# Column-sum kernel: start-up load, tail reduction on the vector engine, PSUM placement and output path reworked

A Trainium2 kernel in Tile, reviewed for correctness before it was run.

## The reference

~~~python
import numpy as np
def setup_inputs():
    batch, seq, dim = 32, 1024, 2048
    return {
        "grad_output": np.random.randn(batch, seq, dim).astype(np.float32),
    }
def reference(grad_output: np.ndarray) -> np.ndarray:
    return np.sum(grad_output, axis=(0, 1)).astype(np.float32)
import numpy as _np_drawn
_drawn = setup_inputs
def setup_inputs():
    _np_drawn.random.seed(23049383)
    return _drawn()
~~~

## The kernel before

This version passed the check below.

~~~python
from contextlib import ExitStack
import concourse.bass as bass
import concourse.tile as tile
from concourse import bass_utils, mybir
from concourse._compat import with_exitstack
P = 128
SLOTS = 3
TILE = 8
TILES = 30
WIDE = 4
DIRECT = 13
LAST = (1, 1)
LOOPS = 9
LANES = 4
FILLER = 256
LEFT = ((0, 512, 1), (512, 512, 2), (1024, 512, 3))
RIGHT = ((1536, 256, 0), (1792, 256, 1))
@with_exitstack
def kernel_body(
    ctx: ExitStack,
    tc: tile.TileContext,
    grad_output: bass.AP,
    out: bass.AP,
):
    nc = tc.nc
    fp32 = mybir.dt.float32
    D = out.shape[-1]
    flat = grad_output.rearrange("b s d -> (b s) d")
    R = flat.shape[0]
    assert (1 + TILE * TILES + DIRECT + sum(LAST)) * P == R
    assert TILES == SLOTS * (LOOPS + 1) and (DIRECT - 1) % LANES == 0
    const_pool = ctx.enter_context(tc.tile_pool(name="const", bufs=1))
    psum_pool = ctx.enter_context(tc.tile_pool(name="psum", bufs=1, space=bass.MemoryType.PSUM))
    ring = const_pool.tile([P, SLOTS * TILE * D], fp32)
    head = const_pool.tile([P, D], fp32)
    ones = const_pool.tile([P, 1], fp32)
    warm = const_pool.tile([1, 1], fp32)
    res = head[0:1, :]
    psum = psum_pool.tile([P, 6 * 512], fp32)
    one, vec, end, used, mm, cp, done = (
        tc.alloc_semaphore(n) for n in ("one", "vec", "end", "used", "mm", "cp", "done")
    )
    head_in = tc.alloc_semaphore("head")
    slot_in = [tc.alloc_semaphore(f"slot{s}") for s in range(SLOTS)]
    row_in = [tc.alloc_semaphore(f"row{j}") for j in range(LANES + 1)]
    last_in = [tc.alloc_semaphore(f"last{i}") for i in range(2 * len(LAST))]
    def rows(at, m):
        return ring[:, at * D : (at + m) * D]
    at_row = 0
    loads = []
    def load(m, dst, lane, after=None, first=None, lo=0, hi=D):
        nonlocal at_row
        if first is None:
            first = at_row
            at_row += P * m
        src = flat[first : first + P * m].rearrange("(p m) d -> p m d", p=P)[:, :, lo:hi]
        loads.append((dst.rearrange("p (m d) -> p m d", m=m), src, lane, after))
    load(1, head[:], head_in)
    for k in range(TILES):
        s = k % SLOTS
        load(TILE, rows(s * TILE, TILE), slot_in[s], (vec, k - 2) if k >= SLOTS else None)
    load(1, rows(LANES, 1), row_in[LANES], (vec, TILES - 2))
    for i in range(DIRECT - 1):
        j = i % LANES
        load(1, rows(j, 1), row_in[j], (used, i - LANES + 1) if i >= LANES else (vec, TILES - 2))
    cut = RIGHT[0][0]
    final = []
    at = (SLOTS * TILE - WIDE) * D
    for lo, hi, pieces in ((0, cut, LEFT), (cut, D, RIGHT)):
        first = at_row
        for m in LAST:
            lane = last_in[len(final)]
            n = m * (hi - lo)
            load(m, ring[:, at : at + n], lane, (end, 1), first, lo, hi)
            final.append((at, m, lo, hi, pieces, lane))
            first += P * m
            at += n
    def issue(dst, src, lane, after):
        dma = nc.sync.dma_start(out=dst, in_=src)
        if after is not None:
            dma._wait_ge(*after)
        dma.then_inc(lane, 16)
    section = tc.tile_critical(no_gpsimd_drain=True)
    section.__enter__()
    for x in loads:
        issue(*x)
    nc.gpsimd.memset(ones[:], 1.0).then_inc(one, 1)
    def take(engine, lane):
        engine.wait_ge(lane, 16).then_inc(lane, -16)
    def vadd(at, other, n):
        return nc.vector.tensor_add(out=rows(at, n), in0=rows(at, n), in1=other)
    def settle():
        nc.vector.drain(fusable=False)
    def fold(at, n):
        return vadd(at, rows(at + n, n), n)
    def tile_sum(s):
        at, before = s * TILE, (s - 1) % SLOTS * TILE
        take(nc.vector, slot_in[s])
        settle()
        vadd(at, rows(before, WIDE), WIDE).then_inc(vec, 1)
        settle()
        return fold(at, WIDE)
    take(nc.vector, slot_in[0])
    fold(0, WIDE)
    nc.vector.wait_ge(head_in, 16)
    settle()
    vadd(0, head[:], 1)
    with nc.vector.Fori(0, LOOPS):
        for s in (1, 2, 0):
            tile_sum(s)
    tile_sum(1)
    tile_sum(2).then_inc(end, 1)
    at = (SLOTS - 1) * TILE
    settle()
    fold(at, 2)
    settle()
    fold(at, 1).then_inc(end, 1)
    sums = {}
    for b, (lo, n, g) in enumerate(LEFT + RIGHT):
        sums[lo] = psum[32 * g : 32 * g + 1, 512 * b : 512 * b + n]
    ready = {}
    def add(at, pieces, base=0, wait=None, used=None, start=False, stop=False):
        for lo, n, g in pieces:
            x = at + lo - base
            mat = nc.tensor.matmul(sums[lo], lhsT=ones[:], rhs=ring[:, x : x + n], start=start, stop=stop)
            if wait is not None:
                mat._wait_ge(*wait)
                wait = None
            if stop:
                mat.then_inc(mm, 1)
                ready[lo] = len(ready) + 1
        if used is not None:
            mat.then_inc(used, 1)
    nc.tensor.wait_ge(one, 1)
    add(LANES * D, LEFT + RIGHT, wait=(row_in[LANES], 16), start=True)
    with nc.tensor.Fori(0, (DIRECT - 1) // LANES):
        for j in range(LANES):
            take(nc.tensor, row_in[j])
            if FILLER:
                nc.tensor.matmul(
                    psum[0:1, 5 * 512 : 5 * 512 + FILLER], lhsT=ones[:], rhs=ring[:, j * D : j * D + FILLER], start=True, stop=True
                )
            add(j * D, LEFT + RIGHT, used=used)
    add((SLOTS - 1) * TILE * D, LEFT + RIGHT, wait=(end, 2))
    for f, (at, m, lo, hi, pieces, lane) in enumerate(final):
        for j in range(m):
            stop = f % len(LAST) == len(LAST) - 1 and j == m - 1
            add(at + j * (hi - lo), pieces, lo, wait=None if j else (lane, 16), stop=stop)
    nc.scalar.copy(out=warm[:], in_=ones[0:1, :])._wait_ge(one, 1)
    for k, (lo, n, g) in enumerate(LEFT + RIGHT):
        copy = nc.vector.tensor_copy if k % 2 else nc.scalar.copy
        copy(out=res[:, lo : lo + n], in_=sums[lo])._wait_ge(mm, ready[lo]).then_inc(cp, 1)
    nc.sync.dma_start(out=out[None, :], in_=res)._wait_ge(cp, len(ready)).then_inc(done, 16)
    section.__exit__(None, None, None)
    with tc.tile_critical(no_gpsimd_drain=True):
        nc.sync.wait_ge(done, 16)
_INS = ['grad_output']
_OUTS = [((2048,), 'float32')]
def kernel(**inputs):
    import numpy as _np
    import concourse.bacc as _bacc
    import concourse.tile as _tile
    from concourse import mybir as _mybir
    from concourse.bass_utils import run_bass_kernel_spmd as _run
    nc = _bacc.Bacc("TRN2", target_bir_lowering=False, num_devices=1)
    arrays, args = {}, []
    for name in _INS:
        a = _np.ascontiguousarray(inputs[name])
        if a.dtype.kind in "iu":
            a = a.astype(_np.int64)
        arrays[f"in_{name}_dram"] = a
        args.append(nc.dram_tensor(f"in_{name}_dram", a.shape, _mybir.dt.from_np(a.dtype), kind="ExternalInput").ap())
    for i, (shape, dtype) in enumerate(_OUTS):
        dt = _mybir.dt.from_np(_np.dtype(dtype))
        args.append(nc.dram_tensor(f"out_{i}_dram", shape, dt, kind="ExternalOutput").ap())
    with _tile.TileContext(nc) as tc:
        kernel_body(tc, *args)
    r = _run(nc, [arrays], core_ids=[0])
    got = tuple(r.results[0][f"out_{i}_dram"] for i in range(len(_OUTS)))
    return got[0]
~~~

## The change

The kernel sums 32768 rows of 2048 floats, folding most rows on the vector engine and handing the rest to ones-matmuls that accumulate in PSUM. This version issues the first row's load before the critical section and shrinks the tail with semaphore-chained folds that narrow each carried height. It also packs the five column pieces into two PSUM banks, one quadrant per piece. Each bank is then evacuated by a single wide copy, scalar for the left and vector for the right, and each half of the result leaves in its own DMA as soon as it is ready.

~~~diff
--- before.py
+++ after.py
@@ -5,17 +5,18 @@
 from concourse._compat import with_exitstack
 P = 128
 SLOTS = 3
 TILE = 8
+FIRST = 4
 TILES = 30
 WIDE = 4
-DIRECT = 13
-LAST = (1, 1)
+SINGLES = 9
+LAST = 2
 LOOPS = 9
 LANES = 4
 FILLER = 256
-LEFT = ((0, 512, 1), (512, 512, 2), (1024, 512, 3))
-RIGHT = ((1536, 256, 0), (1792, 256, 1))
+LEFT = ((0, 512, 0), (512, 512, 1), (1024, 512, 2))
+RIGHT = ((1536, 256, 2), (1792, 256, 3))
 @with_exitstack
 def kernel_body(
     ctx: ExitStack,
     tc: tile.TileContext,
@@ -26,25 +27,23 @@
     fp32 = mybir.dt.float32
     D = out.shape[-1]
     flat = grad_output.rearrange("b s d -> (b s) d")
     R = flat.shape[0]
-    assert (1 + TILE * TILES + DIRECT + sum(LAST)) * P == R
-    assert TILES == SLOTS * (LOOPS + 1) and (DIRECT - 1) % LANES == 0
+    assert (1 + FIRST + TILE * TILES + SINGLES + LAST) * P == R
+    assert TILES == SLOTS * (LOOPS + 1) and SINGLES % LANES == 1
     const_pool = ctx.enter_context(tc.tile_pool(name="const", bufs=1))
     psum_pool = ctx.enter_context(tc.tile_pool(name="psum", bufs=1, space=bass.MemoryType.PSUM))
     ring = const_pool.tile([P, SLOTS * TILE * D], fp32)
     head = const_pool.tile([P, D], fp32)
     ones = const_pool.tile([P, 1], fp32)
     warm = const_pool.tile([1, 1], fp32)
-    res = head[0:1, :]
-    psum = psum_pool.tile([P, 6 * 512], fp32)
-    one, vec, end, used, mm, cp, done = (
-        tc.alloc_semaphore(n) for n in ("one", "vec", "end", "used", "mm", "cp", "done")
-    )
-    head_in = tc.alloc_semaphore("head")
+    seen = const_pool.tile([1, 1], fp32)
+    psum = psum_pool.tile([P, 3 * 512], fp32)
+    names = ("one", "zero", "vec", "step", "used", "mm", "cp", "done")
+    one, zero, vec, step, used, mm, cp, done = (tc.alloc_semaphore(n) for n in names)
     slot_in = [tc.alloc_semaphore(f"slot{s}") for s in range(SLOTS)]
     row_in = [tc.alloc_semaphore(f"row{j}") for j in range(LANES + 1)]
-    last_in = [tc.alloc_semaphore(f"last{i}") for i in range(2 * len(LAST))]
+    last_in = [tc.alloc_semaphore(f"last{i}") for i in range(2 * LAST)]
     def rows(at, m):
         return ring[:, at * D : (at + m) * D]
     at_row = 0
     loads = []
@@ -54,107 +53,124 @@
             first = at_row
             at_row += P * m
         src = flat[first : first + P * m].rearrange("(p m) d -> p m d", p=P)[:, :, lo:hi]
         loads.append((dst.rearrange("p (m d) -> p m d", m=m), src, lane, after))
-    load(1, head[:], head_in)
+    head_load = nc.sync.dma_start(out=head[:], in_=flat[:P]).ins
+    at_row = P
+    load(FIRST, rows(0, FIRST), slot_in[0])
     for k in range(TILES):
-        s = k % SLOTS
-        load(TILE, rows(s * TILE, TILE), slot_in[s], (vec, k - 2) if k >= SLOTS else None)
-    load(1, rows(LANES, 1), row_in[LANES], (vec, TILES - 2))
-    for i in range(DIRECT - 1):
-        j = i % LANES
-        load(1, rows(j, 1), row_in[j], (used, i - LANES + 1) if i >= LANES else (vec, TILES - 2))
+        s = (k + 1) % SLOTS
+        load(TILE, rows(s * TILE, TILE), slot_in[s], (vec, k - 1) if k > 1 else None)
+    free = (vec, TILES - 1)
+    at = TILE
+    single_at = [at + LANES] + [at + j for j in range(LANES)]
+    for i in range(SINGLES):
+        j = 0 if i == 0 else 1 + (i - 1) % LANES
+        load(1, rows(single_at[j], 1), row_in[j], (used, i - LANES) if i > LANES else free)
+    at = (TILE + LANES + 1) * D
+    final = []
     cut = RIGHT[0][0]
-    final = []
-    at = (SLOTS * TILE - WIDE) * D
     for lo, hi, pieces in ((0, cut, LEFT), (cut, D, RIGHT)):
-        first = at_row
-        for m in LAST:
+        for j in range(LAST):
+            n = hi - lo
             lane = last_in[len(final)]
-            n = m * (hi - lo)
-            load(m, ring[:, at : at + n], lane, (end, 1), first, lo, hi)
-            final.append((at, m, lo, hi, pieces, lane))
-            first += P * m
+            load(1, ring[:, at : at + n], lane, free, at_row + j * P, lo, hi)
+            final.append((at, lo, pieces, lane, j == LAST - 1))
             at += n
-    def issue(dst, src, lane, after):
+    nc.vector.tensor_copy(out=seen[:], in_=head[0:1, 0:1])
+    section = tc.tile_critical(no_gpsimd_drain=True)
+    inner = section.__enter__()
+    tc.declare_no_dep(inner, head_load, reason="the vector engine, which alone reads the row, has waited for it")
+    for dst, src, lane, after in loads:
         dma = nc.sync.dma_start(out=dst, in_=src)
         if after is not None:
             dma._wait_ge(*after)
         dma.then_inc(lane, 16)
-    section = tc.tile_critical(no_gpsimd_drain=True)
-    section.__enter__()
-    for x in loads:
-        issue(*x)
     nc.gpsimd.memset(ones[:], 1.0).then_inc(one, 1)
     def take(engine, lane):
         engine.wait_ge(lane, 16).then_inc(lane, -16)
+    def settle():
+        nc.vector.drain(fusable=False)
     def vadd(at, other, n):
         return nc.vector.tensor_add(out=rows(at, n), in0=rows(at, n), in1=other)
-    def settle():
-        nc.vector.drain(fusable=False)
-    def fold(at, n):
-        return vadd(at, rows(at + n, n), n)
-    def tile_sum(s):
-        at, before = s * TILE, (s - 1) % SLOTS * TILE
-        take(nc.vector, slot_in[s])
-        settle()
-        vadd(at, rows(before, WIDE), WIDE).then_inc(vec, 1)
-        settle()
-        return fold(at, WIDE)
+    nc.vector.memset(psum[:, : 2 * 512], 0.0).then_inc(zero, 1)
     take(nc.vector, slot_in[0])
-    fold(0, WIDE)
-    nc.vector.wait_ge(head_in, 16)
-    settle()
     vadd(0, head[:], 1)
     with nc.vector.Fori(0, LOOPS):
         for s in (1, 2, 0):
-            tile_sum(s)
-    tile_sum(1)
-    tile_sum(2).then_inc(end, 1)
-    at = (SLOTS - 1) * TILE
+            at, before = s * TILE, (s - 1) % SLOTS * TILE
+            take(nc.vector, slot_in[s])
+            settle()
+            vadd(at, rows(before, WIDE), WIDE).then_inc(vec, 1)
+            settle()
+            vadd(at, rows(at + WIDE, WIDE), WIDE)
     settle()
-    fold(at, 2)
-    settle()
-    fold(at, 1).then_inc(end, 1)
+    n_vec, n_step = TILES - SLOTS, 0
+    height = WIDE
+    for s, to in ((1, 3), (2, 2), (0, 1)):
+        at, before = s * TILE, (s - 1) % SLOTS * TILE
+        take(nc.vector, slot_in[s])
+        add = vadd(at, rows(before, height), height).then_inc(vec, 1)
+        if n_step:
+            add._wait_ge(step, n_step)
+        n_vec += 1
+        after = (vec, n_vec)
+        height = TILE
+        while height > to:
+            n = min(height // 2, height - to)
+            height -= n
+            vadd(at, rows(at + height, n), n)._wait_ge(*after).then_inc(step, 1)
+            n_step += 1
+            after = (step, n_step)
+    summed = after
     sums = {}
-    for b, (lo, n, g) in enumerate(LEFT + RIGHT):
-        sums[lo] = psum[32 * g : 32 * g + 1, 512 * b : 512 * b + n]
-    ready = {}
-    def add(at, pieces, base=0, wait=None, used=None, start=False, stop=False):
+    for bank, pieces in enumerate((LEFT, RIGHT)):
+        for lo, n, g in pieces:
+            sums[lo] = psum[32 * g : 32 * g + 1, 512 * bank : 512 * bank + n]
+    n_mm = 0
+    def add(at, pieces, base=0, wait=None, start=False, stop=False):
+        nonlocal n_mm
         for lo, n, g in pieces:
             x = at + lo - base
             mat = nc.tensor.matmul(sums[lo], lhsT=ones[:], rhs=ring[:, x : x + n], start=start, stop=stop)
             if wait is not None:
                 mat._wait_ge(*wait)
                 wait = None
             if stop:
                 mat.then_inc(mm, 1)
-                ready[lo] = len(ready) + 1
-        if used is not None:
-            mat.then_inc(used, 1)
+                n_mm += 1
+        return mat
     nc.tensor.wait_ge(one, 1)
-    add(LANES * D, LEFT + RIGHT, wait=(row_in[LANES], 16), start=True)
-    with nc.tensor.Fori(0, (DIRECT - 1) // LANES):
-        for j in range(LANES):
-            take(nc.tensor, row_in[j])
+    nc.tensor.wait_ge(zero, 1)
+    add(single_at[0] * D, LEFT + RIGHT, wait=(row_in[0], 16), start=True)
+    with nc.tensor.Fori(0, (SINGLES - 1) // LANES):
+        for at, lane in zip(single_at[1:], row_in[1:]):
+            take(nc.tensor, lane)
             if FILLER:
                 nc.tensor.matmul(
-                    psum[0:1, 5 * 512 : 5 * 512 + FILLER], lhsT=ones[:], rhs=ring[:, j * D : j * D + FILLER], start=True, stop=True
+                    psum[96:97, 2 * 512 : 2 * 512 + FILLER], lhsT=ones[:], rhs=rows(at, 1)[:, :FILLER], start=True, stop=True
                 )
-            add(j * D, LEFT + RIGHT, used=used)
-    add((SLOTS - 1) * TILE * D, LEFT + RIGHT, wait=(end, 2))
-    for f, (at, m, lo, hi, pieces, lane) in enumerate(final):
-        for j in range(m):
-            stop = f % len(LAST) == len(LAST) - 1 and j == m - 1
-            add(at + j * (hi - lo), pieces, lo, wait=None if j else (lane, 16), stop=stop)
+            add(at * D, LEFT + RIGHT).then_inc(used, 1)
+    add(0, LEFT + RIGHT, wait=summed)
+    for at, lo, pieces, lane, stop in final:
+        add(at, pieces, lo, wait=(lane, 16), stop=stop)
     nc.scalar.copy(out=warm[:], in_=ones[0:1, :])._wait_ge(one, 1)
-    for k, (lo, n, g) in enumerate(LEFT + RIGHT):
-        copy = nc.vector.tensor_copy if k % 2 else nc.scalar.copy
-        copy(out=res[:, lo : lo + n], in_=sums[lo])._wait_ge(mm, ready[lo]).then_inc(cp, 1)
-    nc.sync.dma_start(out=out[None, :], in_=res)._wait_ge(cp, len(ready)).then_inc(done, 16)
+    parts = []
+    at = 2 * TILE * D
+    for bank, (pieces, copy) in enumerate(((LEFT, nc.scalar.copy), (RIGHT, nc.vector.tensor_copy))):
+        n = pieces[0][1]
+        lo, hi = 32 * pieces[0][2], 32 * pieces[-1][2] + 32
+        ready = len(LEFT) if bank == 0 else n_mm
+        res = ring[lo:hi, at : at + n]
+        copy(out=res, in_=psum[lo:hi, 512 * bank : 512 * bank + n])._wait_ge(mm, ready).then_inc(cp, 1)
+        parts.append((pieces[0][0], n, len(pieces), ring[lo:hi:32, at : at + n]))
+        at += n
+    for i, (lo, n, g, res) in enumerate(parts):
+        dst = out[lo : lo + g * n].rearrange("(g n) -> g n", g=g)
+        nc.sync.dma_start(out=dst, in_=res)._wait_ge(cp, i + 1).then_inc(done, 16)
     section.__exit__(None, None, None)
     with tc.tile_critical(no_gpsimd_drain=True):
-        nc.sync.wait_ge(done, 16)
+        nc.sync.wait_ge(done, 32)
 _INS = ['grad_output']
 _OUTS = [((2048,), 'float32')]
 def kernel(**inputs):
     import numpy as _np
~~~

## The check

The check is the build for the chip, then a run in the instruction-level simulator with its race detector on. The run must end, and the outputs must be finite and agree with the reference within bounds. The ways it can end:

A. it passes
B. a data race: two accesses to the same memory (SBUF, PSUM or DRAM) that nothing orders, a PSUM bank conflict among them
C. a semaphore race: a wait that different increments can meet, or an increment or clear that is not ordered with a wait and can change what the wait sees
D. deadlock or hang: instructions wait on each other for ever, whether the build finds the cycle, the simulator stops, or the run times out
E. NaN or inf turns up in an output or on the way
F. wrong values: finite, but they differ from the reference by more than the check allows
G. a read of memory that was never written or still holds another tile's data, or an access out of bounds
H. the build refuses the kernel: no space, an operand or instruction that the hardware rules do not allow, or a check of the builder such as low-precision accumulation
I. the chip stops the program with an error

## The review, before the run

**Row coverage.** 1 + 4 + 240 + 9 + 2 = 256 blocks of 128 rows, which is R. The final halves read blocks 254 and 255, columns 0:1536 and 1536:2048. Safe.

**Ring slots.** Tile k goes to slot (k+1)%3 and waits `(vec, k - 1)`. That increment comes from the add that reads the same slot as `before`, and the slot's own fold was drained earlier. `take` removes 16 before the `vec` increment that permits the next load, so no lane holds two loads. Safe.

**Tail.** The loop gives vec = 27, and the tail adds bring it to 28, 29 and 30.
- Slot 1 folds 8→4→3 (step 2).
- Slot 2 takes three rows and folds 8→4→2 (step 4).
- Slot 0 takes two rows and folds 8→4→2→1 (step 7).

The first tail add stands behind the `settle()` after the loop, every later dependent add waits on `vec` or `step`, and PE waits `summed` = (step, 7) before reading row 0. Safe.

**Singles and last rows.** Rows 8–12 and 13–14 lie in slot 1, which is free at vec 29 (`free`). Reloads wait used 1..4, and two trips of four lanes give 8 increments. SP's queue order blocks nothing PE needs, so there is no cycle.

**PSUM.** LEFT uses bank 0, quadrants 0–2. RIGHT uses bank 1, quadrants 2–3. The filler uses bank 2, quadrant 3. No `start=True` clears another group's bits. The wide copies read partitions the matmuls never write, but the memset of both banks covers them and PE waits `zero`. The scalar copy of bank 0 at mm ≥ 3 can overlap only bank 1 matmuls. All `mm` increments come from PE in order. Safe.

**Result staging.** `res` lies in row 16. Slot 2's last reader is the add that raises vec to 30, and steps 5–7, PE and `mm` follow it. Pieces sit at partitions 0/32/64 and 64/96, so `ring[lo:hi:32, ...]` matches the `(g n)` view. The DMA's partition step is in dim 0.

**Head.** `declare_no_dep` drops the section's edge to `head_load`. What is left is the `seen` copy, if it stays ahead of the section on the vector queue, and the section's entry wait, if `head_load` is scheduled ahead of the section. The two only read `head`, so Tile sees no dependence between them. This is a secondary doubt, as is the builder call itself.

**Output semaphore, the least trusted place.** Both copies carry `._wait_ge(mm, ready).then_inc(cp, 1)`. Bank 0 runs on the scalar engine and bank 1 on the vector engine. The output DMAs wait `._wait_ge(cp, i + 1)`, so the LEFT DMA waits cp ≥ 1 and the RIGHT DMA waits cp ≥ 2.

Value 2 needs both increments and is sound. Value 1 can be reached by either. The scalar copy starts after mm = 3 and the vector copy after mm = 5, but PE's two RIGHT increments depend on nothing the scalar engine does. The Trainium skill's architecture page describes engines as independent streams ordered only through semaphores. If the scalar copy is late, the vector copy raises cp to 1 and the LEFT DMA reads `ring[0:96:32, ...]` before it is written.

The scalar copy would normally win: it gets its start signal earlier, while RIGHT still waits for its own loads. Values would then probably be right, but only timing supports that order. The old code shared `cp` between the same engines but waited for all five increments, which is unambiguous. Splitting the output DMA removed that property. A race detector should report that two unordered increments can satisfy the wait. It might instead report the resulting SBUF race between the scalar write and the DMA read.

`done` is sound: two DMAs add 16 each and the wait is 32.

**Numerics.** The accumulation is fp32 throughout and only the grouping changes. Safe.

Chances: A 9%, B 11%, C 70%, D 1%, E 1%, F 1%, G 2%, H 5%, I 0%.

Forecast: C

## The result

The version failed with a semaphore race.

~~~text
SemaphoreRace: DVE (I-214) increments semaphore 106:cp from 1 to 2 and is not ordered after SP (I-215)'s wait for it >= 1, which can be met by Activation (I-213) (incremented it to 1) and also by this update: on hardware the wait may pass after either.
~~~

## The repair

A later version passed the same check. Against the failing version:

~~~diff
--- before.py
+++ after.py
@@ -38,8 +38,8 @@
     warm = const_pool.tile([1, 1], fp32)
     seen = const_pool.tile([1, 1], fp32)
     psum = psum_pool.tile([P, 3 * 512], fp32)
-    names = ("one", "zero", "vec", "step", "used", "mm", "cp", "done")
-    one, zero, vec, step, used, mm, cp, done = (tc.alloc_semaphore(n) for n in names)
+    names = ("one", "zero", "vec", "step", "used", "mm", "left", "right", "done")
+    one, zero, vec, step, used, mm, left, right, done = (tc.alloc_semaphore(n) for n in names)
     slot_in = [tc.alloc_semaphore(f"slot{s}") for s in range(SLOTS)]
     row_in = [tc.alloc_semaphore(f"row{j}") for j in range(LANES + 1)]
     last_in = [tc.alloc_semaphore(f"last{i}") for i in range(2 * LAST)]
@@ -156,17 +156,17 @@
     nc.scalar.copy(out=warm[:], in_=ones[0:1, :])._wait_ge(one, 1)
     parts = []
     at = 2 * TILE * D
-    for bank, (pieces, copy) in enumerate(((LEFT, nc.scalar.copy), (RIGHT, nc.vector.tensor_copy))):
+    for bank, (pieces, copy, copied) in enumerate(((LEFT, nc.scalar.copy, left), (RIGHT, nc.vector.tensor_copy, right))):
         n = pieces[0][1]
         lo, hi = 32 * pieces[0][2], 32 * pieces[-1][2] + 32
         ready = len(LEFT) if bank == 0 else n_mm
         res = ring[lo:hi, at : at + n]
-        copy(out=res, in_=psum[lo:hi, 512 * bank : 512 * bank + n])._wait_ge(mm, ready).then_inc(cp, 1)
-        parts.append((pieces[0][0], n, len(pieces), ring[lo:hi:32, at : at + n]))
+        copy(out=res, in_=psum[lo:hi, 512 * bank : 512 * bank + n])._wait_ge(mm, ready).then_inc(copied, 1)
+        parts.append((pieces[0][0], n, len(pieces), ring[lo:hi:32, at : at + n], copied))
         at += n
-    for i, (lo, n, g, res) in enumerate(parts):
+    for lo, n, g, res, copied in parts:
         dst = out[lo : lo + g * n].rearrange("(g n) -> g n", g=g)
-        nc.sync.dma_start(out=dst, in_=res)._wait_ge(cp, i + 1).then_inc(done, 16)
+        nc.sync.dma_start(out=dst, in_=res)._wait_ge(copied, 1).then_inc(done, 16)
     section.__exit__(None, None, None)
     with tc.tile_critical(no_gpsimd_drain=True):
         nc.sync.wait_ge(done, 32)
~~~

## Why

**The fault.** The last two Python loops of `kernel_body` share one semaphore, `cp`, between two engines and two waits.

The first loop takes its engine from `((LEFT, nc.scalar.copy), (RIGHT, nc.vector.tensor_copy))`. Each of its two copies ends in `._wait_ge(mm, ready).then_inc(cp, 1)`. The scalar engine therefore adds 1 to `cp`, and the vector engine adds 1 to the same semaphore.

The second loop issues two output DMAs on the SP queue with `._wait_ge(cp, i + 1)`. The LEFT DMA waits for cp ≥ 1 and the RIGHT DMA for cp ≥ 2.

**How the message comes about.** Only one Activation instruction increments `cp`, so I-213 is the copy of LEFT. By the same reasoning DVE's I-214 is the copy of RIGHT. I-215 waits for `>= 1`, so it is the first output DMA, which sends LEFT.

The intended order is this:
- I-213 raises `cp` from 0 to 1.
- I-215's wait passes and the LEFT DMA reads its rows.
- I-214 raises `cp` from 1 to 2, and the RIGHT DMA follows.

In the reported run Activation did make the first increment. Nothing makes that order necessary. I-213 waits for mm ≥ 3 and I-214 for mm ≥ 5, and PE produces both values without waiting for the scalar engine. No wait makes I-214 follow I-213 or I-215. If I-214 finished first, `cp` would be 1 with RIGHT copied and LEFT not, and I-215 would pass. The tool says this: "on hardware the wait may pass after either".

The wait for 2 is sound, because only two increments exist and both must have happened. The version before also shared `cp` between scalar and vector copies, but its single output DMA waited for `len(ready)`, which is 5, the total count. The fault arrived when the output was split into two DMAs and the first was given a partial count.

`mm` is also waited on at a partial count, 3 of 5. All its increments come from PE, in order, with the three LEFT pieces first, so 3 has one meaning. The repaired version keeps that wait and passes.

**The repair.** It replaces `cp` with `left` and `right`. The scalar copy increments `left` and the vector copy `right`, through `.then_inc(copied, 1)`. The semaphore travels in `parts`, and each DMA uses `._wait_ge(copied, 1)`. Each of these two semaphores has one increment and one wait, so a passing wait names the copy that its DMA reads.

This is a cure. LEFT can no longer leave before its copy, and RIGHT no longer waits for LEFT's copy through a count. SP still issues the two DMAs in queue order.

Every changed line belongs to this one substitution: the names, the loop headers, the increment, the tuple and the output DMAs' wait. The folds, PSUM layout, head load and result staging are untouched and pass in the later version.

**What is not settled.** No output of the failing version is shown, so whether its values were right in that run is unknown. How often, if ever, the vector copy would finish first is not run.

## On a chip

It can do harm: if the vector copy finishes before the scalar copy, the LEFT DMA can send the bytes that ring row 16 held before the copy, and some or all of columns 0 to 1535 can come out wrong without an error. This rests on the code and on the Trainium skill's architecture page, which says engines run in parallel and synchronize only through semaphores; no chip run is shown, and the scalar copy's earlier start may hide the fault most of the time.

## The review in hindsight

The review was right in letter and cause. The deciding step was to ask, for each count that is waited for, which increments can make it: "Value 2 needs both increments and is sound. Value 1 can be reached by either." It then checked whether `mm` could order the two copies and found that PE's last increments depend on nothing in the scalar engine.

It also separated this from the older version, where the same two engines shared `cp` but the wait asked for the full count.

It kept the likely timing apart from the ordering. The run agrees, since Activation did make the first increment. "The scalar copy would normally win" is an inference that one run supports but does not measure.

The secondary doubt about `declare_no_dep` and the head row did not materialise: the repaired version leaves those lines unchanged and passes.

## What to carry to other kernels

When one wait for a full count is split into waits for partial counts, list for every partial value which increments can produce it. If two engines increment the semaphore and nothing orders them, a partial count need not say which engine has finished, even when one normally finishes first. Give each producer its own semaphore, or wait for the total. Where a partial count is kept, check that its increments come from one engine and complete in order, as those of `mm` do here; DMAs issued from one engine need not complete in order.
